# FFN weight pipeline: one low-part tile moved from GpSimd to VectorE, block-sum waits moved to the consumers that need them, and the FFN step order retimed

A Trainium2 kernel in raw Bass, reviewed for correctness before it was run.

## The reference

~~~python
import math
import jax, jax.numpy as jnp
from jax import lax
import numpy as np
D_MODEL = 1024
BATCH = 1
SEQ = 512
DEPTH = 2
PLE_DIM = 256
A_HEADS = 8
A_HEAD_DIM = 64
IDX_HEADS = 4
IDX_DIM = 64
TOPK_MAX = 256
B_HEADS = 8
B_NOPE = 64
B_ROPE = 32
B_V = 64
Q_LORA = 384
KV_LORA = 256
C_CH = 512
CONV_W = 31
N_BRANCH = 3
BRANCH_W = 512
FF = (8 * D_MODEL + 3 * 256 - 1) // (3 * 256) * 256
ROPE_THETA = 10000.0
Q_BLOCK = 128
LN_EPS = 1e-5
RMS_EPS = 1e-6
ALPHA = (2 * DEPTH) ** 0.25
OUT_SCALE = (8 * DEPTH) ** -0.25
IN_SIZES = (A_HEADS * A_HEAD_DIM, A_HEAD_DIM, A_HEAD_DIM,
            IDX_HEADS * IDX_DIM, IDX_DIM, IDX_HEADS,
            Q_LORA, KV_LORA, B_ROPE,
            2 * C_CH,
            N_BRANCH * D_MODEL)
IN_SPLITS = tuple(int(v) for v in np.cumsum(IN_SIZES)[:-1])
N_IN = int(sum(IN_SIZES))
kernel_name = "hybrid_dsa_mla_conformer_deepnorm"
def layer_norm(x, g, b):
    xf = x.astype(jnp.float32)
    mu = xf.mean(-1, keepdims=True)
    var = jnp.square(xf - mu).mean(-1, keepdims=True)
    return ((xf - mu) * lax.rsqrt(var + LN_EPS) * g + b).astype(x.dtype)
def rms_norm(x, g):
    xf = x.astype(jnp.float32)
    return (xf * lax.rsqrt(jnp.mean(xf * xf, -1, keepdims=True) + RMS_EPS) * g).astype(x.dtype)
def rope_tables(positions, dim):
    inv = 1.0 / (ROPE_THETA ** (jnp.arange(0, dim, 2, dtype=jnp.float32) / dim))
    ang = positions.astype(jnp.float32)[..., None] * inv
    return jnp.cos(ang), jnp.sin(ang)
def apply_rope(x, cos, sin):
    shp = cos.shape[:2] + (1,) * (x.ndim - 3) + cos.shape[-1:]
    c, s = cos.reshape(shp), sin.reshape(shp)
    x1, x2 = jnp.split(x.astype(jnp.float32), 2, axis=-1)
    return jnp.concatenate([x1 * c - x2 * s, x2 * c + x1 * s], axis=-1).astype(x.dtype)
def to_blocks(a, nb):
    return a.reshape((a.shape[0], nb, Q_BLOCK) + a.shape[2:]).swapaxes(0, 1)
def from_blocks(a):
    a = a.swapaxes(0, 1)
    return a.reshape((a.shape[0], a.shape[1] * a.shape[2]) + a.shape[3:])
def dsa_attention(q, k, v, q_idx, k_idx, w_idx):
    B, S, H, D = q.shape
    nb = S // Q_BLOCK
    top_k = min(TOPK_MAX, S // 4)
    scale = D ** -0.5
    kpos = jnp.arange(S)
    gather = jax.vmap(lambda t, i: t[i])
    def one_block(args):
        qb, qib, wb, i = args
        qpos = i * Q_BLOCK + jnp.arange(Q_BLOCK)
        logits = jnp.einsum('bqhd,bkd->bqhk', qib, k_idx, preferred_element_type=jnp.float32) * (IDX_DIM ** -0.5)
        score = jnp.einsum('bqh,bqhk->bqk', wb.astype(jnp.float32) * (IDX_HEADS ** -0.5), jax.nn.relu(logits))
        causal = kpos[None, :] <= qpos[:, None]
        score = jnp.where(causal[None], score, -jnp.inf)
        _, sel = lax.top_k(score, top_k)
        valid = sel <= qpos[None, :, None]
        k_sel = gather(k, sel)
        v_sel = gather(v, sel)
        s = jnp.einsum('bqhd,bqkd->bqhk', qb, k_sel, preferred_element_type=jnp.float32) * scale
        s = jnp.where(valid[:, :, None, :], s, -jnp.inf)
        pr = jax.nn.softmax(s, axis=-1)
        return jnp.einsum('bqhk,bqkd->bqhd', pr.astype(v.dtype), v_sel)
    out = lax.map(one_block, (to_blocks(q, nb), to_blocks(q_idx, nb), to_blocks(w_idx, nb), jnp.arange(nb)))
    return from_blocks(out)
def causal_attention(q, k, v):
    B, S, H, Dq = q.shape
    nb = S // Q_BLOCK
    scale = Dq ** -0.5
    kpos = jnp.arange(S)
    def one_block(args):
        qb, i = args
        qpos = i * Q_BLOCK + jnp.arange(Q_BLOCK)
        s = jnp.einsum('bqhd,bkhd->bhqk', qb, k, preferred_element_type=jnp.float32) * scale
        s = jnp.where((kpos[None, :] <= qpos[:, None])[None, None], s, -jnp.inf)
        pr = jax.nn.softmax(s, axis=-1)
        return jnp.einsum('bhqk,bkhd->bqhd', pr.astype(v.dtype), v)
    out = lax.map(one_block, (to_blocks(q, nb), jnp.arange(nb)))
    return from_blocks(out)
def conformer_conv(u, conv_w, conv_b, ln_g, ln_b):
    a, g = jnp.split(u, 2, axis=-1)
    h = a * jax.nn.sigmoid(g)
    h = lax.conv_general_dilated(h, conv_w[:, None, :].astype(h.dtype), window_strides=(1,),
                                 padding=((CONV_W - 1, 0),),
                                 dimension_numbers=('NWC', 'WIO', 'NWC'),
                                 feature_group_count=C_CH) + conv_b
    return jax.nn.silu(layer_norm(h, ln_g, ln_b))
def hybrid_layer(x, p_i, rope_a, rope_b, w_in, b_gate, q_norm_g, w_uq, kv_norm_g, w_ukv,
                 conv_w, conv_b, conv_ln_g, conv_ln_b, w_branch, w_out, ln1_g, ln1_b,
                 w_ffn_in, w_ffn_out, w_ple_gate, w_ple_proj, ln2_g, ln2_b):
    B, S, _ = x.shape
    cos_a, sin_a = rope_a
    cos_b, sin_b = rope_b
    h = x @ w_in
    qa, ka, va, qi, ki, wi, cq, ckv, kr, conv_in, gate_pre = jnp.split(h, IN_SPLITS, axis=-1)
    qa = apply_rope(qa.reshape(B, S, A_HEADS, A_HEAD_DIM), cos_a, sin_a)
    ka = apply_rope(ka, cos_a, sin_a)
    qi = apply_rope(qi.reshape(B, S, IDX_HEADS, IDX_DIM), cos_a, sin_a)
    ki = apply_rope(ki, cos_a, sin_a)
    y_a = dsa_attention(qa, ka, va, qi, ki, wi).reshape(B, S, BRANCH_W)
    qb = (rms_norm(cq, q_norm_g) @ w_uq).reshape(B, S, B_HEADS, B_NOPE + B_ROPE)
    q_nope, q_rope = jnp.split(qb, [B_NOPE], axis=-1)
    q_rope = apply_rope(q_rope, cos_b, sin_b)
    kvb = (rms_norm(ckv, kv_norm_g) @ w_ukv).reshape(B, S, B_HEADS, B_NOPE + B_V)
    k_nope, v_b = jnp.split(kvb, [B_NOPE], axis=-1)
    k_rope = apply_rope(kr, cos_b, sin_b)
    q_full = jnp.concatenate([q_nope, q_rope], axis=-1)
    k_full = jnp.concatenate([k_nope, jnp.broadcast_to(k_rope[:, :, None, :], (B, S, B_HEADS, B_ROPE))], axis=-1)
    y_b = causal_attention(q_full, k_full, v_b).reshape(B, S, BRANCH_W)
    y_c = conformer_conv(conv_in, conv_w, conv_b, conv_ln_g, conv_ln_b)
    gates = jax.nn.sigmoid(gate_pre.reshape(B, S, N_BRANCH, D_MODEL) + b_gate)
    merged = (gates[:, :, 0] * (y_a @ w_branch[0])
              + gates[:, :, 1] * (y_b @ w_branch[1])
              + gates[:, :, 2] * (y_c @ w_branch[2]))
    x = layer_norm(ALPHA * x + merged @ w_out, ln1_g, ln1_b)
    f_gate, f_up = jnp.split(x @ w_ffn_in, 2, axis=-1)
    ffn = (jax.nn.silu(f_gate) * f_up) @ w_ffn_out
    ple = jax.nn.sigmoid(x @ w_ple_gate) * (p_i @ w_ple_proj)
    return layer_norm(ALPHA * x + ffn + ple, ln2_g, ln2_b)
def setup_inputs(seed: int = 0) -> dict:
    key = jax.random.key(seed)
    ks = jax.random.split(key, 24)
    f32 = jnp.float32
    nrm = lambda k, shp, sc: jax.random.normal(k, shp, f32) * sc
    L, D = DEPTH, D_MODEL
    offset = jax.random.randint(ks[2], (BATCH, 1), 0, SEQ, dtype=jnp.int32)
    return {
        "x": nrm(ks[0], (BATCH, SEQ, D), 1.0),
        "p": nrm(ks[1], (DEPTH, BATCH, SEQ, PLE_DIM), 1.0),
        "positions": offset + jnp.arange(SEQ, dtype=jnp.int32)[None, :],
        "w_in": nrm(ks[3], (L, D, N_IN), D ** -0.5),
        "b_gate": nrm(ks[4], (L, N_BRANCH, D), 0.02),
        "q_norm_g": 1.0 + nrm(ks[5], (L, Q_LORA), 0.02),
        "w_uq": nrm(ks[6], (L, Q_LORA, B_HEADS * (B_NOPE + B_ROPE)), Q_LORA ** -0.5),
        "kv_norm_g": 1.0 + nrm(ks[7], (L, KV_LORA), 0.02),
        "w_ukv": nrm(ks[8], (L, KV_LORA, B_HEADS * (B_NOPE + B_V)), KV_LORA ** -0.5),
        "conv_w": nrm(ks[9], (L, CONV_W, C_CH), CONV_W ** -0.5),
        "conv_b": nrm(ks[10], (L, C_CH), 0.02),
        "conv_ln_g": 1.0 + nrm(ks[11], (L, C_CH), 0.02),
        "conv_ln_b": nrm(ks[12], (L, C_CH), 0.02),
        "w_branch": nrm(ks[13], (L, N_BRANCH, BRANCH_W, D), BRANCH_W ** -0.5 * OUT_SCALE),
        "w_out": nrm(ks[14], (L, D, D), D ** -0.5 * OUT_SCALE),
        "ln1_g": 1.0 + nrm(ks[15], (L, D), 0.02),
        "ln1_b": nrm(ks[16], (L, D), 0.02),
        "w_ffn_in": nrm(ks[17], (L, D, 2 * FF), D ** -0.5),
        "w_ffn_out": nrm(ks[18], (L, FF, D), FF ** -0.5 * OUT_SCALE),
        "w_ple_gate": nrm(ks[19], (L, D, D), D ** -0.5),
        "w_ple_proj": nrm(ks[20], (L, PLE_DIM, D), PLE_DIM ** -0.5 * OUT_SCALE),
        "ln2_g": 1.0 + nrm(ks[21], (L, D), 0.02),
        "ln2_b": nrm(ks[22], (L, D), 0.02),
    }
def reference(x, p, positions, w_in, b_gate, q_norm_g, w_uq, kv_norm_g, w_ukv, conv_w, conv_b,
              conv_ln_g, conv_ln_b, w_branch, w_out, ln1_g, ln1_b, w_ffn_in, w_ffn_out,
              w_ple_gate, w_ple_proj, ln2_g, ln2_b):
    rope_a = rope_tables(positions, A_HEAD_DIM)
    rope_b = rope_tables(positions, B_ROPE)
    for i in range(DEPTH):
        x = hybrid_layer(x, p[i], rope_a, rope_b, w_in[i], b_gate[i], q_norm_g[i], w_uq[i],
                         kv_norm_g[i], w_ukv[i], conv_w[i], conv_b[i], conv_ln_g[i], conv_ln_b[i],
                         w_branch[i], w_out[i], ln1_g[i], ln1_b[i], w_ffn_in[i], w_ffn_out[i],
                         w_ple_gate[i], w_ple_proj[i], ln2_g[i], ln2_b[i])
    return x
_drawn_inputs = setup_inputs
def setup_inputs(seed=0):
    import zlib
    import numpy as np
    out = dict(_drawn_inputs(seed))
    spreads = {}
    factors = {'b_gate': 8.0,
     'q_norm_g': 8.0,
     'w_uq': 3.286,
     'kv_norm_g': 8.0,
     'conv_b': 8.0,
     'conv_ln_g': 8.0,
     'conv_ln_b': 8.0}
    for name, (base, spread) in spreads.items():
        noise = np.random.default_rng([zlib.crc32(name.encode()), seed]).standard_normal(out[name].shape)
        drawn = base * np.exp(spread * noise) if base else spread * noise
        out[name] = __import__('jax').numpy.asarray(drawn.astype(out[name].dtype))
    for name, factor in factors.items():
        out[name] = (out[name] * factor).astype(out[name].dtype)
    return out
~~~

## The kernel before

This version passed the check below.

Parts that the change does not touch are left out, as marked.

~~~python
from contextlib import ExitStack
import numpy as np
import concourse.bass as bass
from concourse import mybir
ALU = mybir.AluOpType
ACT = mybir.ActivationFunctionType
F32 = mybir.dt.float32
F32R = mybir.dt.float32r
I32 = mybir.dt.int32
P = 128
D = 1024
S = 512
L = 2
NT = S // P
DK = D // P
PLE = 256
AH, AD = 8, 64
IH, ID = 4, 64
TOPK = min(256, S // 4)
BH, BN, BR, BV = 8, 64, 32, 64
BQ = BN + BR
QL, KVL = 384, 256
CC, CW = 512, 31
CK = CC // P
FF = (8 * D + 3 * 256 - 1) // (3 * 256) * 256
FK = FF // P
THETA = 10000.0
LN_EPS, RMS_EPS = 1e-5, 1e-6
ALPHA = float((2 * L) ** 0.25)
assert TOPK == P
C_QA = 0
C_KA = C_QA + AH * AD
C_VA = C_KA + AD
C_QI = C_VA + AD
C_KI = C_QI + IH * ID
C_WI = C_KI + ID
C_CQ = C_WI + IH
C_CKV = C_CQ + QL
C_KR = C_CKV + KVL
C_CA = C_KR + BR
C_CG = C_CA + CC
C_GATE = C_CG + CC
N_IN = C_GATE + 3 * D
NEG = -1e30
TAKEN = -3e38
TOKEN_GROUPS = [("idx", 452, 2, 4), ("cq", 416, 2, 4), ("ckv", 256, 4, 2), ("qa", 512, 2, 4)]
TOKEN_GROUPS += [("uq", 384, 2, 2)] * 2 + [("ukv", 512, 2, 1)] * 2
GROUP_K = {"idx": DK, "cq": DK, "ckv": DK, "qa": DK, "uq": QL // P, "ukv": KVL // P}
OUTS = NT * len(TOKEN_GROUPS)
G_KI, G_KA, G_VA, G_WI = 256, 320, 384, 448
T_CONV = 14
T_U = T_CONV + 4
T_GATE = T_U + 6 + 4
GATES = 3 * DK
T_BR = T_GATE + GATES
T_OUT = T_BR + 12
T_PP = T_OUT + DK
T_R = T_PP + 4
NR, NG = 2, DK // 2
NS = NG + FK - NR
T_S = T_R + 2 * NR
T_FO = T_S + 2 * NS
PARTS = -(-FK // DK)
TILES = T_FO + PARTS * DK
assert TILES % 4 == 0
TILE = 1024
LEAD = 3
WS = 4
STAT = (0, 6)
FILL, FILL_BANK = ((3, 0, 0), (6, 3, 9)), (7, 4)
FIRST = 452
POOL_OUT = (7, 6)
OUT_ORDER = (0, 1, 7, 2, 6, 3, 4, 5)
EARLY = 2
SQUARES_AT = {4 * PARTS + 1: (0, 1), 4 * PARTS + 2: (2,), 5 * PARTS: (3, 4), 6 * PARTS: (5,), 7 * PARTS: (6,)}
IN_BANK = 5
TOTAL_BANK = (6, 5)
START = 1
# ... lines 79 to 83 left out
NPAR = _at
HALVED = PAR["gq"]
UNITS = 2 * AH * NT
GATE_ORDER = ([(0, n) for n in range(DK)] + [(2, n) for n in range(4)] + [(1, n) for n in range(DK)]
              + [(2, n) for n in range(4, DK)])
TURN_LAG, VALUE_LAG, NORM_LAG = 2, 3, 4
SLOTS = UNITS + VALUE_LAG
PREP = {4 * h - 3: ("B", h) for h in range(1, BH)}
PREP |= {UNITS // 2 + 8 * p - 3: ("A", p) for p in range(AH // 2)}
HEADS = UNITS // NT
PT = 3 * P
Y_SPLIT = {57 + c: c for c in range(4)}
KA_SLOT = 8
SELECT_ROUNDS, SELECT_FRONT = TOPK // 8, 12
SELECT = [(k, part, qt) for k in range(SELECT_ROUNDS) for part in range(2) for qt in range(NT - 1, 0, -1)]
SELECT_LATE = SELECT[6 * SELECT_FRONT:]
LATE_SLOT = 2
KEEP_SLOT = LATE_SLOT + len(SELECT_LATE) // 2
POOL_TAPS = 14
POOL_TAPS_AT = {T_GATE + LEAD + n: range(2 * n, 2 * n + 2) for n in range(POOL_TAPS // 2)}
V_LOW_AT = {T_GATE + LEAD + n: h for h, n in enumerate((2, 3, 5, 6, 7, 9, 10), 1)}
KA_LOW_AT = T_GATE + LEAD + POOL_TAPS // 2
CONV_ORDER = (1, 0, 2, 3)
TAPS = [(j, k) for j in CONV_ORDER for k in range(POOL_TAPS if j == 0 else 0, CW)]
# ... lines 108 to 113 left out
CONV_ADD_AT = {1: T_GATE + 17, 2: T_GATE + 21, 3: T_BR + 2}
SWISH_AT = {3: (0, 1, 2), 4: (3, 4)}
# ... lines 116 to 146 left out
STEPS = attention_steps()
TURN_AT, LOW_AT, BANK_AT = {}, {}, {}
# ... lines 149 to 157 left out
BANKED = list(BANK_AT)
TURNS, LOWS = len(TURN_AT), len(LOW_AT)
# ... lines 160 to 167 left out
HALF = S // 2
HT = TILE // 2
RING = 2 * WS
KH = DK // 2
FFN_UNITS = []
# ... lines 173 to 176 left out
UNIT_AT = {u: i for i, u in enumerate(FFN_UNITS)}
NU = len(FFN_UNITS)
LOW_UNITS = [u for u in FFN_UNITS if u[0] not in ("a11", "a12", "a22")]
LOW_UNIT_AT = {u: i for i, u in enumerate(LOW_UNITS)}
NLOW = len(LOW_UNITS)
PRODUCT = {"a11": ("x", 0, 0), "a12": ("x", KH, 0), "s4": ("x", KH, HALF), "s1": ("t", 0, 0), "s3": ("t", 1, 0),
           "s2": ("t", 2, 0), "a22": ("t", 3, 0)}
A_BANK, E_BANK, B_BANK, G_BANK, S1_BANK, S2_BANK, S4_BANK = (0, 1), 2, 3, 4, 5, 6, 7
R_BANKS = ((2, 3), (1, 4))
T3, T2, T4, T1 = 1, 2, 3, 0
T_MADE = {T3: 4, T2: 8, T4: 12, T1: 13}
T_ORDER = (T3, T2, T4, T1)
def ffn_steps():
    act = [(-9, ("t high", T3)), (-8.9, ("gate", 0)), (-8.8, ("t high", T2)), (-4.4, ("gate", 1)), (-1.4, ("t high", T4)),
           (1.2, ("t high", T1)), (10, ("hidden high", 0)), (17, ("hidden high", 1))]
    act += [(1.6 + 0.6 * j, ("bias", j)) for j in range(DK)]
    dve = [(-9, ("t", T3)), (-8.9, ("t", T2)), (-8.8, ("t low", T3)), (-8.7, ("t low", T2)), (-8.6, ("hidden", 0)),
           (-6, ("sum3", 0)), (-4.6, ("sum1", 0)), (-2.4, ("t", T4)), (-0.3, ("t", T1)), (-0.2, ("t low", T4)),
           (-0.1, ("t low", T1)), (1.55, ("hidden", 1)), (11, ("hidden low", 0)), (18, ("hidden low", 1))]
    pool = []
    for i, (kind, j) in enumerate(FFN_UNITS):
        act.append((i - (6 if kind in ("a12", "a22") else 5) + 0.5, ("high", i)))
        if kind not in ("a11", "a12", "a22"):
            dve.append((i - 4 + 0.5, ("low", i)))
    for j in range(NS):
        at = {kind: UNIT_AT[(kind, j)] for kind in PRODUCT}
        late = 1 if j < NG else 0
        act += [(at["a11"] + 1, ("m1", j)), (at["s3"] + 1, ("m7", j)), (at["s2"] + 1, ("u2", j)),
                (at["a12"] + 2 + late, ("th first", j)), (at["s4"] + 1, ("th second", j))]
        if j >= NG:
            act += [(at["a22"] + 3, ("high first", j)), (at["s4"] + 3, ("high second", j))]
        dve += [(at["a12"] + 1, ("c11", j)), (at["a22"] + 1, ("c21", j)), (at["s1"] + 1, ("c22", j)),
                (at["a22"] + 2 + late, ("product first", j)), (at["a22"] + 4, ("low first", j)),
                (at["s4"] + 2, ("product second", j)), (at["s4"] + 4, ("low second", j)),
                (at["s2"] - 6, ("sum2", j)), (at["a11"] - 1 + 0.6, ("sum4", j))]
        pool += [(at[kind] - 5, ("low", at[kind])) for kind in ("a11", "a12", "a22")]
        if j < NS - 1:
            at = UNIT_AT[("a11", j + 1)]
            dve += [(at - 6 if j else 0.2, ("sum3", j + 1)), (at - 4.4, ("sum1", j + 1))]
    act += [(NU - 6 + 0.6, ("tile", 0)), (NU - 4 + 0.6, ("tile", 1)), (NU - 2 + 0.6, ("tile", 2))]
    return [sorted(steps, key=lambda step: step[0]) for steps in (act, dve, pool)]
FFN_ACT, FFN_DVE, FFN_POOL = ffn_steps()
def raw_count(t):
    if t < T_S + 4:
        return t // 2 + 1
    if t < T_FO:
        return T_S // 2 + (t - T_S) // 4 + 1
    return T_S // 2 + NS // 2 + (t - T_FO) // 2 + 1
RAWS = raw_count(TILES - 1)
SCRATCH_T = 9
SCRATCH = SCRATCH_T + IH * (NT - 1)
FRONT = [("tile", t) for t in range(T_CONV)] + [("scratch", n) for n in range(4)] + [("tile", T_CONV)]
# ... lines 229 to 232 left out
CONV_PLACE = {}
# ... lines 234 to 237 left out
VS_ATTN = V_FRONT
VS_CONV = VS_ATTN + V_ATTN
VS_LN1 = VS_CONV + V_CONV
VS_FI = VS_LN1 + V_LN1
V_FI = NR + NG + 3 * (NS - NG)
VS_LN2 = VS_FI + V_FI
V_LAYER = VS_LN2 + V_LN2
# ... lines 245 to 256 left out
def build(nc, x_t, ple_t, pos, freq, weights, params, out):
    with ExitStack() as ctx:
        BASE = 2176
        def sb(name, offset, shape, dt=F32):
            return nc.alloc_sbuf_tensor_at("sb_" + name, shape, dt, offset=BASE + offset)
        def sem(name):
            return ctx.enter_context(nc.semaphore(name))
# ... lines 264 to 354 left out
        psum = ctx.enter_context(nc.psum_tensor("banks", [P, 8, 512], F32))
# ... lines 356 to 392 left out
        z_ready, x_high, x_ready, z_full = (
            sem("z_ready"), sem("x_high"), sem("x_ready"), sem("z_full"))
        mean_copied, scale_copied, centered_out, scaled_out = (
            sem("mean_copied"), sem("scale_copied"), sem("centered_out"), sem("scaled_out"))
        p_high, p_low, pp_out, gated, h_done, ffn_th, ffn_s, ffn_high = (
            sem("p_high"), sem("p_low"), sem("pp_out"), sem("gated"), sem("h_done"), sem("ffn_th"), sem("ffn_s"),
            sem("ffn_high"))
        raw2_loaded = [sem("raw2_loaded0"), sem("raw2_loaded1")]
        x_raw = sem("x_raw")
        t_made, t_high, t_low = sem("t_made"), sem("t_high"), sem("t_low")
        unit_high, unit_low, unit_used = sem("unit_high"), sem("unit_low"), sem("unit_used")
        a11_low = sem("a11_low")
        sum1, sum3, sum2, sum4 = sem("sum1"), sem("sum3"), sem("sum2"), sem("sum4")
        m1_copied, m7_copied, u2_copied = sem("m1_copied"), sem("m7_copied"), sem("u2_copied")
        c11_ready, c21_ready, c22_ready = sem("c11_ready"), sem("c21_ready"), sem("c22_ready")
        th_first, th_second, product_first, product_second, high_first, high_second = (
            sem("th_first"), sem("th_second"), sem("product_first"), sem("product_second"), sem("high_first"),
            sem("high_second"))
        vec = sem("vec")
# ... lines 412 to 439 left out
        def _(sp):
            for t in range(2):
                sp.dma_start(wraw[:, t, :], weights[t]).then_inc(raw_loaded[t], 16)
                for j in range(2 * t, DK if t else 2):
                    sp.dma_start(u[:, j], x_t[:, j]).then_inc(x_loaded[j], 16)
            sp.wait_ge(first_low, 1)
            def load(t, tile):
                sp.wait_ge(lo_ready, tile - 1)
                sp.dma_start(wraw[:, t, :], weights[bass.ds(tile, 1)].rearrange("a p n -> (a p) n")).then_inc(
                    raw_loaded[t], 16)
            def load_block(j, c, layer, tile):
                sp.wait_ge(lo_ready, tile - 3)
                loaded = (raw_loaded, raw2_loaded)[j % 2][c]
                sp.dma_start(raw_tile(j, c), weights[bass.ds(tile, 1)].rearrange("a p n -> (a p) n")).then_inc(loaded, 16)
            for layer in range(L):
                first = layer * TILES
                with sp.Fori(first // 2 + (layer == 0), (first + T_S) // 2 + 1) as m:
                    for t in range(2):
                        load(t, m * 2 + t)
                for j in range(1, NS + 1):
                    for c in range(2):
                        load_block(j, c, layer, first + T_S + 2 * j + c)
# ... lines 462 to 464 left out
            for k, j in enumerate(OUT_ORDER):
                sp.wait_ge(z_full, k + 1)
                sp.dma_start(out[:, j], u[:, j]).then_inc(out_stored, 16)
            sp.wait_ge(out_stored, 16 * DK)
        @block.gpsimd
        def _(pool):
# ... lines 471 to 475 left out
            nc.gpsimd.memset(small[:, 76:128], 0.0).then_inc(consts_ready, 1)
            pool.wait_ge(zeroed, 2)
            nc.gpsimd.affine_select(out=ident[:], in_=ident[:], compare_op=ALU.not_equal, fill=1.0, base=0,
                                    pattern=[[-1, P]], channel_multiplier=1).then_inc(consts_ready, 1)
            nc.gpsimd.affine_select(out=causal[:, S - P:S], in_=causal[:, S - P:S], compare_op=ALU.is_ge, fill=NEG,
                                    base=0, pattern=[[-1, P]], channel_multiplier=1).then_inc(consts_ready, 1)
            def low(t, first):
                pool.wait_ge(hi_ready, first + (t + 1))
                nc.gpsimd.tensor_tensor(wl[:, t % WS, :], wraw[:, t % 2, :], wh[:, t % WS, :].bitcast(F32),
                                        ALU.subtract).then_inc(lo_ready, 1)
            pool.wait_ge(hi_ready, 1)
            nc.gpsimd.tensor_tensor(wl[:, 0, FIRST:TILE], wraw[:, 0, FIRST:TILE], wh[:, 0, FIRST:TILE].bitcast(F32),
                                    ALU.subtract).then_inc(lo_ready, 1)
            for k in range(1, WS):
                low(k, 0)
            def tiles(layer, a, b):
                with pool.Fori(layer * TILES // WS + a // WS, layer * TILES // WS + b // WS) as i:
                    for k in range(WS):
                        low(k, i * WS)
            def tap(layer, k):
                product, acc, h, w = yb[:, 2], yb[:, 3], hconv[:, 0, k:k + S], column("cw", k)
                at = layer * (POOL_TAPS - 1) + k
                if k == 0:
                    pool.wait_ge(conv_in, layer * CK + 1)
                    nc.gpsimd.tensor_scalar(acc, h, w, column("cb", 0), ALU.mult, ALU.add).then_inc(tapped, 1)
                    return
                pool.wait_ge(tapped, layer * POOL_TAPS + k)
                nc.gpsimd.tensor_scalar(product, h, w, None, ALU.mult).then_inc(product_ready, 1)
                pool.wait_ge(product_ready, at)
                nc.gpsimd.tensor_tensor(acc, acc, product, ALU.add).then_inc(tapped, 1)
            def add_blocks(total, block, layer, j, ready, base, done):
                pool.wait_ge(ready, base + (j + 1))
                if j > 1:
                    pool.wait_ge(done, layer * (CK - 1) + (j - 1))
                nc.gpsimd.tensor_tensor(total[:], block(0) if j == 1 else total[:], block(j), ALU.add).then_inc(done, 1)
            for layer in range(L):
# ... lines 512 to 514 left out
                for t in range(T_GATE, T_OUT):
# ... lines 516 to 518 left out
                    if t in V_LOW_AT:
                        n = V_LOW_AT[t]
                        pool.wait_ge(v_high, layer * BH + (n + 1))
                        nc.gpsimd.tensor_tensor(ukv_r[:, :, n * P + BN:n * P + P], ukv[:, :, n * P + BN:n * P + P],
                                                ukv_r[:, :, n * P:n * P + BN].bitcast(F32),
                                                ALU.subtract).then_inc(v_low, 1)
                    if t == KA_LOW_AT + 1:
                        pool.wait_ge(selected, layer * (NT - 1) + (NT - 1))
                        for qt in range(1, NT):
                            span = slice(wide(qt), wide(qt) + width(qt))
                            nc.gpsimd.tensor_scalar(keep_bias[:, span], work[:, span], -2e38, NEG, ALU.is_gt,
                                                    ALU.mult).then_inc(keep_ready, 1)
                    if t == KA_LOW_AT:
                        pool.wait_ge(ka_high, layer + 1)
                        nc.gpsimd.tensor_tensor(ka_l[:], ka_t[:], ka_h[:].bitcast(F32),
                                                ALU.subtract).then_inc(ka_ready, 1)
                        pool.wait_ge(va_high, layer + 1)
                        nc.gpsimd.tensor_tensor(idx_r[:, :, G_VA:G_VA + AD], h_idx[:, :, G_VA:G_VA + AD],
                                                idx_r[:, :, G_VA - AD:G_VA].bitcast(F32),
# ... lines 538 to 541 left out
                    if t == T_BR + 1:
                        for c in range(4):
                            pool.wait_ge(y_high, layer * 12 + (c + 1))
                            nc.gpsimd.tensor_tensor(yl[1][:, c], yb[:, c], yh[1][:, c].bitcast(F32),
                                                    ALU.subtract).then_inc(yb_low, 1)
                    if t == T_BR + 3:
                        for j in range(1, CK):
                            add_blocks(csq_sum, lambda j: csq[:, j], layer, j, squared_c, layer * CK, csq_added)
                pool.sem_inc(passed, 1)
                tiles(layer, T_OUT, T_S)
                for _, (what, n) in FFN_POOL:
                    kind, j = FFN_UNITS[n]
                    pool.wait_ge(unit_high, layer * NU + (n + 1))
                    if kind != "a11":
                        pool.wait_ge(sum4, layer * NS + (j + 1))
                    nc.gpsimd.tensor_tensor(ring(wl, n), raw_unit(kind, j), ring(wh, n).bitcast(F32),
                                            ALU.subtract).then_inc(a11_low if kind == "a11" else lo_ready, 1)
                tiles(layer, T_FO, TILES)
            pool.wait_ge(u_ready, L * 16 + 2)
            pool.wait_ge(mean_copied, 1)
            for j in POOL_OUT:
                nc.gpsimd.tensor_tensor(u[:, j], u[:, j], sq[1][:, 0], ALU.subtract).then_inc(centered_out, 1)
            pool.wait_ge(scale_copied, 1)
            for k, j in enumerate(POOL_OUT):
                pool.wait_ge(centered_out, k + 1)
                nc.gpsimd.tensor_tensor(u[:, j], u[:, j], sq[1][:, 1], ALU.mult).then_inc(scaled_out, 1)
        def logit(n):
# ... lines 569 to 580 left out
        def _(act):
# ... lines 582 to 587 left out
            nc.scalar.activation(warm, eps_ln, ACT.Copy).then_inc(warmed, 1)
            def high(t, first):
                act.wait_ge(tile_used, first + (max(t - WS + 1, 0) + START))
                act.wait_ge(raw_loaded[t % 2], 16 * (first // TILES * RAWS + raw_count(t)))
                nc.scalar.activation(wh[:, t % WS, :], wraw[:, t % 2, :], ACT.Copy).then_inc(hi_ready, 1)
            def gate(t, first, bank, dst, bias, done):
                act.wait_ge(tile_used, first + (t + 1 + START))
                nc.scalar.activation(dst, psum[:, bank, :], ACT.Tanh, scale=0.5, bias=bias).then_inc(done, 1)
            def attention(layer, first):
                units, turns = layer * UNITS, layer * TURNS
                def arrived(kind, n, part=""):
                    act.wait_ge(turned, turns + (TURN_AT[(kind, n, part)] + 1))
                def rope_keys():
# ... lines 601 to 714 left out
            for layer in range(L):
# ... lines 716 to 840 left out
                def ffn(what, n):
                    at = layer * NS
                    used = layer * NU + 1
                    if what == "high":
                        kind, j = FFN_UNITS[n]
                        if n < RING:
                            act.wait_ge(tile_used, first + (T_R + n // 2 + 1 + START))
                        else:
                            act.wait_ge(unit_used, used + (n - RING))
                        if kind in ("a11", "a12", "a22"):
                            c = 0 if kind == "a12" else 1
                            if j % 2:
                                act.wait_ge(raw2_loaded[c], 16 * (layer * NS // 2 + (j + 1) // 2))
                            else:
                                act.wait_ge(raw_loaded[c], 16 * (layer * RAWS + raw_count(T_S + 2 * j + c)))
                        else:
                            act.wait_ge({"s1": sum1, "s2": sum2, "s3": sum3, "s4": sum4}[kind], at + (j + 1))
                        nc.scalar.activation(ring(wh, n), raw_unit(kind, j), ACT.Copy).then_inc(unit_high, 1)
                    elif what == "tile":
                        act.wait_ge(unit_used, used + (NU - RING + 2 * n + 1))
# ... lines 861 to 863 left out
                    elif what == "t high":
                        act.wait_ge(t_made, layer * T_MADE[T1] + T_MADE[n])
                        nc.scalar.activation(t_hi[:, n], t_raw[:, n], ACT.Copy,
                                             scale=-1.0 if n in (T2, T4) else 1.0).then_inc(t_high, 1)
                    elif what == "bias":
                        act.wait_ge(x_ready, layer * 16 + (DK + n + 1))
                        act.wait_ge(t_made, layer * T_MADE[T1] + T_MADE[T1])
                        nc.scalar.activation(u[:, n], u[:, n], ACT.Identity, bias=column("l1b", n)).then_inc(x_raw, 1)
                    elif what == "gate":
# ... lines 873 to 876 left out
                    elif what == "m1":
                        act.wait_ge(unit_used, used + UNIT_AT[("a11", n)])
                        if at + n > 0:
                            act.wait_ge(c11_ready, at + n)
# ... lines 881 to 886 left out
                    elif what == "u2":
                        act.wait_ge(unit_used, used + UNIT_AT[("s2", n)])
                        if at + n > 0:
                            act.wait_ge(c21_ready, at + n)
# ... lines 891 to 896 left out
                    elif what == "th second" and n < NG:
                        act.wait_ge(c22_ready, at + (n + 1))
                        act.wait_ge(unit_used, used + UNIT_AT[("s4", n)])
                        nc.scalar.activation(psum[:, A_BANK[n % 2], :], psum[:, A_BANK[n % 2], :], ACT.Tanh,
                                             scale=0.5).then_inc(th_second, 1)
                    elif what == "th first":
                        act.wait_ge(c11_ready, at + (n + 1))
                        if n == NG:
                            act.wait_ge(h_done, layer * FK + NR)
                        nc.scalar.activation(th_half[0], psum[:, G_BANK, 0:HALF], ACT.Tanh,
                                             scale=0.5).then_inc(th_first, 1)
                    elif what == "high first":
                        act.wait_ge(product_first, at + (n + 1))
                        if n == NS - 2:
                            act.wait_ge(lo_ready, first + (T_S + 2 * NS - 1))
                        nc.scalar.activation(hh[:, n - NG + NR, 0:HALF], psum[:, G_BANK, 0:HALF], ACT.Copy,
                                             scale=-0.5).then_inc(high_first, 1)
                    elif what == "th second":
                        act.wait_ge(unit_used, used + UNIT_AT[("s4", n)])
                        nc.scalar.activation(th_half[1], psum[:, A_BANK[n % 2], 0:HALF], ACT.Tanh,
                                             scale=0.5).then_inc(th_second, 1)
                    elif what == "high second":
                        act.wait_ge(product_second, at + (n + 1))
                        nc.scalar.activation(hh[:, n - NG + NR, HALF:S], psum[:, A_BANK[n % 2], 0:HALF], ACT.Copy,
                                             scale=-0.5).then_inc(high_second, 1)
                def high_tile(t):
                    act.wait_ge(raw_loaded[t % 2], 16 * (layer * RAWS + raw_count(t)))
                    nc.scalar.activation(wh[:, t % WS, :], wraw[:, t % 2, :], ACT.Copy).then_inc(hi_ready, 1)
                high(T_R + LEAD, first)
                for _, (what, n) in FFN_ACT:
# ... lines 927 to 953 left out
                        ins.then_inc(z_full, 1)
        @block.tensor
        def _(pe):
            def three(out, wh_, wl_, xh_, xl_, start, stop, onto=False):
                nc.tensor.matmul(out, wh_, xh_, start=start, stop=False, skip_group_check=onto)
                nc.tensor.matmul(out, wh_, xl_, start=False, stop=False, skip_group_check=onto)
                return nc.tensor.matmul(out, wl_, xh_, start=False, stop=stop, skip_group_check=onto)
            def arrived(t, first):
                pe.wait_ge(lo_ready, first + (t + 1))
            def project(t, first, src_h, src_l, nk, outs, ready=None, ks=None):
                ks = range(nk) if ks is None else ks
                arrived(t, first)
                n = len(outs) * P
                h = wh[:, t % WS, 0:nk * n].rearrange("p (k n) -> p k n", k=nk)
                lw = wl[:, t % WS, 0:nk * n].rearrange("p (k n) -> p k n", k=nk)
                for c, bank in enumerate(outs):
                    for k in ks:
                        if ready is not None and c == 0:
                            ready(k)
                        last = three(psum[:, bank, :], h[:, k, c * P:c * P + P], lw[:, k, c * P:c * P + P],
                                     src_h[:, k], src_l[:, k], k == 0, k == nk - 1)
# ... lines 975 to 1142 left out
            def norm(layer, n, before=None, between=None):
# ... lines 1144 to 1160 left out
                pe.wait_ge(diag_ready, layer * 2 + (n + 1))
                nc.tensor.matmul(scale, ones_d[:], sums[n][:, 1], start=True, stop=True).then_inc(spread, 1)
                if layer < L - 1 or n == 0:
                    fill(FILL[n][2], FILL_BANK[n])
# ... lines 1165 to 1184 left out
            for layer in range(L):
# ... lines 1186 to 1205 left out
                pe.wait_ge(masked, layer * UNITS + UNITS)
                nc.tensor.matmul(psum[:, 0, :], ones_d[:], conv_sum[:], start=True, stop=True).then_inc(stat_ready, 1)
                for q in range(12):
                    br = (1, 0, 2)[q // 4]
# ... lines 1210 to 1213 left out
                    if q == 2:
                        pe.wait_ge(csq_added, layer * (CK - 1) + (CK - 1))
                        nc.tensor.matmul(psum[:, 1, :], ones_d[:], csq_sum[:], start=True,
                                         stop=True).then_inc(stat_ready, 1)
                    if q == 4:
                        pe.wait_ge(y_low, layer * 8 + 4)
# ... lines 1220 to 1224 left out
                def merged_block(kk):
                    pe.wait_ge(merged_low, layer * DK + (kk + 1))
                def side_by_side(t, bank, src_h, src_l, ready):
                    for c in range(2):
                        arrived(t + c, first)
# ... lines 1230 to 1247 left out
                norm(layer, 0, lambda: embedding(0, 0, layer, first), lambda: embedding(0, 1, layer, first))
                for q in range(1, 4):
                    for c in range(2):
                        embedding(q, c, layer, first)
                def x_block(kk):
                    pe.wait_ge(x_ready, layer * 16 + (DK + kk + 1))
                side_by_side(T_R, R_BANKS[0][0], xh, xl, x_block)
                pe.wait_ge(pp_out, layer * DK + DK)
                for c in range(2):
                    project(T_R + 2 + c, first, xh, xl, DK, [R_BANKS[1][c]])
                def unit(i):
                    kind, j = FFN_UNITS[i]
                    at = layer * NS + j
                    source, k0, token = PRODUCT[kind]
                    if kind in ("a12", "a22"):
                        arrived(T_S + 2 * j + (kind == "a22"), first)
                    elif kind == "a11":
                        pe.wait_ge(a11_low, at + 1)
                    else:
# ... lines 1267 to 1307 left out
                for j in range(DK):
                    pe.wait_ge(u_ready, layer * 16 + (DK + j + 1))
                    if j < 2:
                        pe.wait_ge((c21_ready, c11_ready)[j], layer * NS + NS)
                    for part in range(PARTS):
                        pe.wait_ge(h_done, layer * FK + min(DK * (part + 1), FK))
# ... lines 1314 to 1320 left out
        def _(dve):
# ... lines 1322 to 1342 left out
            for j in range(DK):
                dve.wait_ge(x_high, j + 1)
                v.tensor_tensor(xl[:, j], u[:, j], xh[:, j].bitcast(F32), ALU.subtract).then_inc(x_ready, 1)
            dve.wait_ge(tables_in, 32)
            ang = rope_tmp[:, 0, 64:256].rearrange("p (t f) -> p t f", t=NT)
# ... lines 1348 to 1600 left out
            for layer in range(L):
# ... lines 1602 to 1756 left out
                dve.wait_ge(pp_out, layer * DK + DK)
                def ffn(what, n):
                    at = layer * NS
                    used = layer * NU + 1
                    if what == "low":
                        kind, j = FFN_UNITS[n]
                        dve.wait_ge(unit_high, layer * NU + (n + 1))
                        v.tensor_tensor(ring(wl, n), raw_unit(kind, j), ring(wh, n).bitcast(F32),
                                        ALU.subtract).then_inc(unit_low, 1)
                    elif what == "t" and n == T3:
                        for k in range(KH):
                            v.scalar_tensor_tensor(t_raw[:, T3, k], u[:, KH + k, last_half], bias_step[:, k:k + 1],
                                                   u[:, k, last_half], ALU.add, ALU.subtract).then_inc(t_made, 1)
                    elif what == "t" and n == T2:
                        dve.wait_ge(t_made, made + T_MADE[T3])
                        for k in range(KH):
                            v.scalar_tensor_tensor(t_raw[:, T2, k], u[:, k, first_half], column("l1b", k),
                                                   t_raw[:, T3, k], ALU.add, ALU.add).then_inc(t_made, 1)
                    elif what == "t" and n == T4:
                        dve.wait_ge(t_made, made + T_MADE[T2])
                        for k in range(KH):
                            v.scalar_tensor_tensor(t_raw[:, T4, k], u[:, KH + k, first_half], column("l1b", KH + k),
                                                   t_raw[:, T2, k], ALU.add, ALU.subtract).then_inc(t_made, 1)
                    elif what == "t" and n == T1:
                        v.tensor_tensor(t_raw[:, T1], u[:, 0:KH, first_half], u[:, 0:KH, last_half],
# ... lines 1782 to 1790 left out
                    elif what == "hidden":
# ... lines 1792 to 1794 left out
                        steps.wait()
                        dve.wait_ge(tile_used, first + (T_R + 2 * n + 2 + START))
                        v.tensor_tensor(tc, tc, psum[:, R_BANKS[n][1], :], ALU.mult).then_inc(ffn_s, 1)
                    elif what == "hidden low":
                        dve.wait_ge(ffn_high, layer * NR + (n + 1))
                        v.scalar_tensor_tensor(hl[:, n, :], th[:, n, :], 0.5, hh[:, n, :].bitcast(F32), ALU.mult,
                                               ALU.subtract).then_inc(h_done, 1)
                    elif what == "sum3":
                        i, j = UNIT_AT[("s3", n)], n
                        for c in range(2):
                            if j % 2:
                                dve.wait_ge(raw2_loaded[c], 16 * (layer * NS // 2 + (j + 1) // 2))
                            else:
                                dve.wait_ge(raw_loaded[c], 16 * (layer * RAWS + raw_count(T_S + 2 * j + c)))
                        if i < RING:
                            dve.wait_ge(tile_used, first + (T_R + i // 2 + 1 + START))
                        else:
                            dve.wait_ge(unit_used, used + (i - RING))
                        v.tensor_tensor(raw_unit("s3", j), raw_unit("a11", j), raw_unit("a21", j),
                                        ALU.add).then_inc(sum3, 1)
                    elif what == "sum1":
                        if n >= 1:
                            dve.wait_ge(unit_low, layer * NLOW + (LOW_UNIT_AT[("s1", n - 1)] + 1))
                        v.tensor_tensor(raw_unit("s1", n), raw_unit("a22", n), raw_unit("a21", n),
                                        ALU.add).then_inc(sum1, 1)
                    elif what == "sum2":
                        dve.wait_ge(sum1, at + (n + 1))
                        if n >= 1:
                            dve.wait_ge(unit_low, layer * NLOW + (LOW_UNIT_AT[("s2", n - 1)] + 1))
                            dve.wait_ge(sum4, at + n)
                        v.tensor_tensor(raw_unit("s2", n), raw_unit("s1", n), raw_unit("a11", n),
                                        ALU.add).then_inc(sum2, 1)
                    elif what == "sum4":
                        dve.wait_ge(sum2, at + (n + 1))
                        if n >= 1:
                            dve.wait_ge(unit_low, layer * NLOW + (LOW_UNIT_AT[("s4", n - 1)] + 1))
                        v.tensor_tensor(raw_unit("s4", n), raw_unit("s2", n), raw_unit("a12", n),
                                        ALU.add).then_inc(sum4, 1)
                    elif what == "c11":
                        dve.wait_ge(unit_used, used + UNIT_AT[("a12", n)])
# ... lines 1835 to 1881 left out
                        dve.wait_ge((th_first, th_second)[c], at + (n + 1))
                        steps.done(v.scalar_tensor_tensor(g, th_half[c], 1.0, g, ALU.add, ALU.mult))
                        steps.wait()
                        dve.wait_ge((c21_ready, c22_ready)[c], at + (n + 1))
                        v.tensor_tensor(g, g, up_half[c], ALU.mult).then_inc((product_first, product_second)[c], 1)
                    elif what == "low first":
                        dve.wait_ge(high_first, layer * (NS - NG) + (n - NG + 1))
                        if n == NS - 2:
                            dve.wait_ge(lo_ready, first + (T_S + 2 * NS))
                        k = n - NG + NR
                        steps.done(v.scalar_tensor_tensor(hl[:, k, 0:HALF], psum[:, G_BANK, 0:HALF], -0.5,
                                                          hh[:, k, 0:HALF].bitcast(F32), ALU.mult, ALU.subtract))
                    elif what == "low second":
                        dve.wait_ge(high_second, layer * (NS - NG) + (n - NG + 1))
                        k = n - NG + NR
                        v.scalar_tensor_tensor(hl[:, k, HALF:S], psum[:, A_BANK[n % 2], 0:HALF], -0.5,
                                               hh[:, k, HALF:S].bitcast(F32), ALU.mult, ALU.subtract).then_inc(h_done, 1)
                for _, (what, n) in FFN_DVE:
                    ffn(what, n)
# ... lines 1901 to 1903 left out
                steps.end("V_LN2", V_LN2 - (len(POOL_OUT) if layer == L - 1 else 0))
def padded(tiles):
    return np.concatenate([tiles, np.zeros(tiles.shape[:2] + (TILE - tiles.shape[2],), tiles.dtype)], axis=2)
def token_tiles(w, ncol, nk):
    k = w.shape[0] // P
    rows = np.zeros((k // nk, P, nk, TILE // nk), w.dtype)
# ... lines 1910 to 1949 left out
_OUT = (P, DK, S)
def kernel(x, p, positions, w_in, b_gate, q_norm_g, w_uq, kv_norm_g, w_ukv, conv_w, conv_b, conv_ln_g, conv_ln_b,
# ... lines 1952 to 1979 left out
    args = [nc.dram_tensor(n, a.shape, mybir.dt.from_np(a.dtype), kind="ExternalInput").ap()
            for n, a in arrays.items()]
    args.append(nc.dram_tensor("out", _OUT, F32, kind="ExternalOutput").ap())
# ... lines 1983 to 1987 left out
~~~

## The change

The change shortens the start of the seven-product FFN and relieves GpSimd there. VectorE computes the low half of the last tile before the FFN blocks and signals `r_low`. GpSimd then passes that on as one `lo_ready` count. GpSimd no longer waits for `sum4` before splitting a12 and a22. That wait moves to the SP reloads and to the hidden-state writes that reuse the raw blocks, and several early VectorE and ScalarE steps are reordered.

~~~diff
--- before.py
+++ after.py
@@ -186,14 +186,15 @@
 T3, T2, T4, T1 = 1, 2, 3, 0
 T_MADE = {T3: 4, T2: 8, T4: 12, T1: 13}
 T_ORDER = (T3, T2, T4, T1)
 def ffn_steps():
-    act = [(-9, ("t high", T3)), (-8.9, ("gate", 0)), (-8.8, ("t high", T2)), (-4.4, ("gate", 1)), (-1.4, ("t high", T4)),
+    act = [(-9, ("t high", T3)), (-8.9, ("t high", T2)), (-8.8, ("gate", 0)), (-4.4, ("gate", 1)), (-1.4, ("t high", T4)),
            (1.2, ("t high", T1)), (10, ("hidden high", 0)), (17, ("hidden high", 1))]
     act += [(1.6 + 0.6 * j, ("bias", j)) for j in range(DK)]
-    dve = [(-9, ("t", T3)), (-8.9, ("t", T2)), (-8.8, ("t low", T3)), (-8.7, ("t low", T2)), (-8.6, ("hidden", 0)),
-           (-6, ("sum3", 0)), (-4.6, ("sum1", 0)), (-2.4, ("t", T4)), (-0.3, ("t", T1)), (-0.2, ("t low", T4)),
-           (-0.1, ("t low", T1)), (1.55, ("hidden", 1)), (11, ("hidden low", 0)), (18, ("hidden low", 1))]
+    dve = [(-9, ("t", T3)), (-8.95, ("t", T2)), (-8.9, ("tile low", T_R + 3)), (-8.8, ("t low", T3)),
+           (-8.7, ("t low", T2)), (-8.6, ("hidden", 0)), (-6, ("sum3", 0)), (-4.6, ("sum1", 0)), (-3.9, ("sum4", 0)),
+           (-1.4, ("t", T4)), (-0.3, ("t", T1)), (-0.2, ("t low", T4)), (-0.1, ("t low", T1)), (1.55, ("hidden", 1)),
+           (11, ("hidden low", 0)), (18, ("hidden low", 1))]
     pool = []
     for i, (kind, j) in enumerate(FFN_UNITS):
         act.append((i - (6 if kind in ("a12", "a22") else 5) + 0.5, ("high", i)))
         if kind not in ("a11", "a12", "a22"):
@@ -206,14 +207,16 @@
         if j >= NG:
             act += [(at["a22"] + 3, ("high first", j)), (at["s4"] + 3, ("high second", j))]
         dve += [(at["a12"] + 1, ("c11", j)), (at["a22"] + 1, ("c21", j)), (at["s1"] + 1, ("c22", j)),
                 (at["a22"] + 2 + late, ("product first", j)), (at["a22"] + 4, ("low first", j)),
-                (at["s4"] + 2, ("product second", j)), (at["s4"] + 4, ("low second", j)),
-                (at["s2"] - 6, ("sum2", j)), (at["a11"] - 1 + 0.6, ("sum4", j))]
+                (at["s4"] + 2, ("product second", j)), (at["s4"] + (3 if late else 4), ("low second", j)),
+                (at["s2"] - 6, ("sum2", j))]
+        if j:
+            dve.append((at["a11"] - 1 + 0.6, ("sum4", j)))
         pool += [(at[kind] - 5, ("low", at[kind])) for kind in ("a11", "a12", "a22")]
         if j < NS - 1:
             at = UNIT_AT[("a11", j + 1)]
-            dve += [(at - 6 if j else 0.2, ("sum3", j + 1)), (at - 4.4, ("sum1", j + 1))]
+            dve += [(at - 6 if j else 1.56, ("sum3", j + 1)), (at - 4.4, ("sum1", j + 1))]
     act += [(NU - 6 + 0.6, ("tile", 0)), (NU - 4 + 0.6, ("tile", 1)), (NU - 2 + 0.6, ("tile", 2))]
     return [sorted(steps, key=lambda step: step[0]) for steps in (act, dve, pool)]
 FFN_ACT, FFN_DVE, FFN_POOL = ffn_steps()
 def raw_count(t):
@@ -398,8 +401,9 @@
             sem("p_high"), sem("p_low"), sem("pp_out"), sem("gated"), sem("h_done"), sem("ffn_th"), sem("ffn_s"),
             sem("ffn_high"))
         raw2_loaded = [sem("raw2_loaded0"), sem("raw2_loaded1")]
         x_raw = sem("x_raw")
+        r_low = sem("r_low")
         t_made, t_high, t_low = sem("t_made"), sem("t_high"), sem("t_low")
         unit_high, unit_low, unit_used = sem("unit_high"), sem("unit_low"), sem("unit_used")
         a11_low = sem("a11_low")
         sum1, sum3, sum2, sum4 = sem("sum1"), sem("sum3"), sem("sum2"), sem("sum4")
@@ -448,8 +452,10 @@
                 sp.dma_start(wraw[:, t, :], weights[bass.ds(tile, 1)].rearrange("a p n -> (a p) n")).then_inc(
                     raw_loaded[t], 16)
             def load_block(j, c, layer, tile):
                 sp.wait_ge(lo_ready, tile - 3)
+                if j >= 2:
+                    sp.wait_ge(sum4, layer * NS + (j - 1))
                 loaded = (raw_loaded, raw2_loaded)[j % 2][c]
                 sp.dma_start(raw_tile(j, c), weights[bass.ds(tile, 1)].rearrange("a p n -> (a p) n")).then_inc(loaded, 16)
             for layer in range(L):
                 first = layer * TILES
@@ -547,14 +553,16 @@
                     if t == T_BR + 3:
                         for j in range(1, CK):
                             add_blocks(csq_sum, lambda j: csq[:, j], layer, j, squared_c, layer * CK, csq_added)
                 pool.sem_inc(passed, 1)
-                tiles(layer, T_OUT, T_S)
+                tiles(layer, T_OUT, T_R)
+                for t in range(T_R, T_S - 1):
+                    low(t, first)
+                pool.wait_ge(r_low, layer + 1)
+                pool.sem_inc(lo_ready, 1)
                 for _, (what, n) in FFN_POOL:
                     kind, j = FFN_UNITS[n]
                     pool.wait_ge(unit_high, layer * NU + (n + 1))
-                    if kind != "a11":
-                        pool.wait_ge(sum4, layer * NS + (j + 1))
                     nc.gpsimd.tensor_tensor(ring(wl, n), raw_unit(kind, j), ring(wh, n).bitcast(F32),
                                             ALU.subtract).then_inc(a11_low if kind == "a11" else lo_ready, 1)
                 tiles(layer, T_FO, TILES)
             pool.wait_ge(u_ready, L * 16 + 2)
@@ -908,8 +916,9 @@
                     elif what == "high first":
                         act.wait_ge(product_first, at + (n + 1))
                         if n == NS - 2:
                             act.wait_ge(lo_ready, first + (T_S + 2 * NS - 1))
+                            act.wait_ge(sum4, layer * NS + NS)
                         nc.scalar.activation(hh[:, n - NG + NR, 0:HALF], psum[:, G_BANK, 0:HALF], ACT.Copy,
                                              scale=-0.5).then_inc(high_first, 1)
                     elif what == "th second":
                         act.wait_ge(unit_used, used + UNIT_AT[("s4", n)])
@@ -959,11 +968,12 @@
                 nc.tensor.matmul(out, wh_, xl_, start=False, stop=False, skip_group_check=onto)
                 return nc.tensor.matmul(out, wl_, xh_, start=False, stop=stop, skip_group_check=onto)
             def arrived(t, first):
                 pe.wait_ge(lo_ready, first + (t + 1))
-            def project(t, first, src_h, src_l, nk, outs, ready=None, ks=None):
+            def project(t, first, src_h, src_l, nk, outs, ready=None, ks=None, waits=True):
                 ks = range(nk) if ks is None else ks
-                arrived(t, first)
+                if waits:
+                    arrived(t, first)
                 n = len(outs) * P
                 h = wh[:, t % WS, 0:nk * n].rearrange("p (k n) -> p k n", k=nk)
                 lw = wl[:, t % WS, 0:nk * n].rearrange("p (k n) -> p k n", k=nk)
                 for c, bank in enumerate(outs):
@@ -1253,9 +1263,11 @@
                     pe.wait_ge(x_ready, layer * 16 + (DK + kk + 1))
                 side_by_side(T_R, R_BANKS[0][0], xh, xl, x_block)
                 pe.wait_ge(pp_out, layer * DK + DK)
                 for c in range(2):
-                    project(T_R + 2 + c, first, xh, xl, DK, [R_BANKS[1][c]])
+                    if c == 1:
+                        pe.wait_ge(r_low, layer + 1)
+                    project(T_R + 2 + c, first, xh, xl, DK, [R_BANKS[1][c]], waits=c == 0)
                 def unit(i):
                     kind, j = FFN_UNITS[i]
                     at = layer * NS + j
                     source, k0, token = PRODUCT[kind]
@@ -1762,8 +1774,12 @@
                         kind, j = FFN_UNITS[n]
                         dve.wait_ge(unit_high, layer * NU + (n + 1))
                         v.tensor_tensor(ring(wl, n), raw_unit(kind, j), ring(wh, n).bitcast(F32),
                                         ALU.subtract).then_inc(unit_low, 1)
+                    elif what == "tile low":
+                        dve.wait_ge(hi_ready, first + (n + 1))
+                        v.tensor_tensor(wl[:, n % WS, :], wraw[:, n % 2, :], wh[:, n % WS, :].bitcast(F32),
+                                        ALU.subtract).then_inc(r_low, 1)
                     elif what == "t" and n == T3:
                         for k in range(KH):
                             v.scalar_tensor_tensor(t_raw[:, T3, k], u[:, KH + k, last_half], bias_step[:, k:k + 1],
                                                    u[:, k, last_half], ALU.add, ALU.subtract).then_inc(t_made, 1)
@@ -1887,8 +1903,9 @@
                     elif what == "low first":
                         dve.wait_ge(high_first, layer * (NS - NG) + (n - NG + 1))
                         if n == NS - 2:
                             dve.wait_ge(lo_ready, first + (T_S + 2 * NS))
+                            dve.wait_ge(sum4, layer * NS + NS)
                         k = n - NG + NR
                         steps.done(v.scalar_tensor_tensor(hl[:, k, 0:HALF], psum[:, G_BANK, 0:HALF], -0.5,
                                                           hh[:, k, 0:HALF].bitcast(F32), ALU.mult, ALU.subtract))
                     elif what == "low second":
~~~

## The check

The check is the build for the chip, then a run in the instruction-level simulator with its race detector on. The run must end, and the outputs must be finite and agree with the reference within bounds. The ways it can end:

A. it passes
B. a data race: two accesses to the same memory (SBUF, PSUM or DRAM) that nothing orders, a PSUM bank conflict among them
C. a semaphore race: a wait that different increments can meet, or an increment or clear that is not ordered with a wait and can change what the wait sees
D. deadlock or hang: instructions wait on each other for ever, whether the build finds the cycle, the simulator stops, or the run times out
E. NaN or inf turns up in an output or on the way
F. wrong values: finite, but they differ from the reference by more than the check allows
G. a read of memory that was never written or still holds another tile's data, or an access out of bounds
H. the build refuses the kernel: no space, an operand or instruction that the hardware rules do not allow, or a check of the builder such as low-precision accumulation
I. the chip stops the program with an error

## The review, before the run

**Tile numbers.** T_OUT = 64, T_R = 76, T_S = 80, NS = 24. `tiles(layer, T_OUT, T_R)` covers whole groups of four. `range(T_R, T_S - 1)` adds 76, 77 and 78. The `sem_inc` stands for tile 79, so `lo_ready` still reaches first+80.

**Tile 79 on VectorE.**
- It waits `hi_ready, first + (n + 1)` = first+80, so raw and high parts are present.
- `high(79)` already waited for slot 3 to be used, so writing `wl[:, 3]` is ordered.
- PE waits `r_low, layer + 1` before that project. The high part is covered transitively.
- SP refills `wraw[1]` with tile 81 only at `lo_ready` ≥ first+80, which needs the relay. Safe.

**Least trusted place: `pool.sem_inc(lo_ready, 1)`.**
- The preceding `low(78)` may still be running. `r_low` depends on `high(79)`, whose raw load needs only `lo_ready` ≥ first+78, so tile 77.
- No semaphore orders completion of `low(78)` before the relay. If the increment overtakes it, `lo_ready` ≥ first+79 is met early.
- PE would then read `wl[:, 2]`, and SP would load tile 80 over `wraw[0]`, while GpSimd still uses both.
- The Trainium skill's PSUM page warns that an increment on a sequencer-only instruction is not a completion signal.
- Against this, every `lo_ready` increment still comes from GpSimd in program order. The tile-79 load starts after `low(77)` and is followed by a copy and a subtract, so `low(78)` very likely finishes first. The passing version already uses `pool.sem_inc(passed, 1)`. Whether the detector separates the relay from completion order decides between A and C.

**Raw block reuse.**
- `load_block(j)` overwrites block j−2. Its new wait, `sum4, layer * NS + (j - 1)`, is exactly completion of sum4(j−2).
- sum3, sum1 and sum2 of that block precede it on VectorE. ScalarE and GpSimd reads are covered by the old `lo_ready` wait.
- j = 1 uses raw2, last read in the previous layer. j = 24 waits for sum4(22).
- Block 23 shares space with the last hidden slots. Both `n == NS - 2` branches now add `sum4, layer * NS + NS`, replacing what `lo_ready` used to imply.

**Order on VectorE.**
- sum4(0) at −3.9 waits for sum2(0), placed at `at["s2"] - 6`. sum2 must follow sum1(0) at −4.6, so s2 is at least unit 2. Unit 2 gives −4.0, just before −3.9. A later s2 would deadlock, but the chosen constant fits unit 2. The unit list is not shown.
- sum3(1) at 1.56 must precede sum1(1), which relies on its load wait. With a11(1) at unit 6, sum1(1) is at 1.6.
- T order stays T3, T2, T4, T1, so the `T_MADE` counts hold. "t high" T4 on ScalarE waits only for VectorE steps that need earlier ScalarE steps.
- Swapping "gate 0" and "t high" T2 makes no cycle. VectorE reaches `tile low` without needing gate 0, and PE needs only `r_low`.
- Gate "low second" at s4+3 still follows "product second" at s4+2.

**Ring slots.** GpSimd's low writes still wait `unit_high`, which follows the `unit_used` or `tile_used` wait on ScalarE.

**Build.** `first` in the GpSimd loop must be defined in lines not shown. One more semaphore is added. Shapes and dtypes copy the existing `low`.

**Numerics.** The same subtraction runs on another engine, and the order of sums is unchanged. The s4 buffer is written earlier. Its address is not shown, but its first write still follows the `pp_out` wait that ends the embedding phase.

Chances: A 0.52, B 0.12, C 0.20, D 0.06, E 0.01, F 0.02, G 0.02, H 0.04, I 0.01.

Forecast: A

## The result

The version failed with a semaphore race.

~~~text
SemaphoreRace: Pool (I-803) increments semaphore 103:lo_ready from 79 to 80 and is not ordered after SP (I-23517)'s wait for it >= 79, which can be met by Pool (I-801) (incremented it to 79) and also by this update: on hardware the wait may pass after either.
~~~

## The repair

A later version passed the same check. Against the failing version:

~~~diff
--- before.py
+++ after.py
@@ -552,19 +552,21 @@
                                                     ALU.subtract).then_inc(yb_low, 1)
                     if t == T_BR + 3:
                         for j in range(1, CK):
                             add_blocks(csq_sum, lambda j: csq[:, j], layer, j, squared_c, layer * CK, csq_added)
                 pool.sem_inc(passed, 1)
                 tiles(layer, T_OUT, T_R)
                 for t in range(T_R, T_S - 1):
                     low(t, first)
                 pool.wait_ge(r_low, layer + 1)
-                pool.sem_inc(lo_ready, 1)
+                pool.wait_ge(lo_ready, first + (T_S - 1))
+                for _ in range(1):
+                    pool.sem_inc(lo_ready, 1)
                 for _, (what, n) in FFN_POOL:
                     kind, j = FFN_UNITS[n]
                     pool.wait_ge(unit_high, layer * NU + (n + 1))
                     nc.gpsimd.tensor_tensor(ring(wl, n), raw_unit(kind, j), ring(wh, n).bitcast(F32),
                                             ALU.subtract).then_inc(a11_low if kind == "a11" else lo_ready, 1)
                 tiles(layer, T_FO, TILES)
             pool.wait_ge(u_ready, L * 16 + 2)
             pool.wait_ge(mean_copied, 1)
             for j in POOL_OUT:
@@ -857,18 +859,20 @@
                             act.wait_ge(unit_used, used + (n - RING))
                         if kind in ("a11", "a12", "a22"):
                             c = 0 if kind == "a12" else 1
                             if j % 2:
                                 act.wait_ge(raw2_loaded[c], 16 * (layer * NS // 2 + (j + 1) // 2))
                             else:
                                 act.wait_ge(raw_loaded[c], 16 * (layer * RAWS + raw_count(T_S + 2 * j + c)))
                         else:
                             act.wait_ge({"s1": sum1, "s2": sum2, "s3": sum3, "s4": sum4}[kind], at + (j + 1))
+                            if kind == "s2" and j == 0:
+                                act.wait_ge(sum4, at + 1)
                         nc.scalar.activation(ring(wh, n), raw_unit(kind, j), ACT.Copy).then_inc(unit_high, 1)
                     elif what == "tile":
                         act.wait_ge(unit_used, used + (NU - RING + 2 * n + 1))
                         if n == 0:
                             act.sem_inc(hi_ready, 2 * NS)
                         high_tile(T_FO + n)
                     elif what == "t high":
                         act.wait_ge(t_made, layer * T_MADE[T1] + T_MADE[n])
                         nc.scalar.activation(t_hi[:, n], t_raw[:, n], ACT.Copy,
~~~

## Which parts matter

Each of these was run through the same check:

- only the part of the repair at lines 561 to 561 (from `pool.sem_inc(lo_ready, 1)`) of the failing version: failed with a data race ("PsumBankConflict: PSUM bank conflict (core 0): Activation READ(banks) and the earlier DVE READ(banks) both use PSUM bank 6, partitions 0-31, and nothing orders them: the earlier instruction is DVE instruction #763 and engine Activation is only synchronized with DVE instructions through #762. Two engines may not access one 2048-byte PSUM bank within the same 32-partition quadrant at the same time, reads included and whether or not their bytes overlap (here partitions 0-127 on DVE and 0-127 on Activation): the bank is one single-ported RAM per partition an")
- only the part of the repair at lines 866 to 866 (from `nc.scalar.activation(ring(wh, n), raw_unit(kind, j), ACT.Copy).then_in`) of the failing version: failed with a semaphore race, as before

## Why

**The fault.** Tile 79's `lo_ready` count no longer comes from a GpSimd subtraction. It comes from these lines:

`pool.wait_ge(r_low, layer + 1)`
`pool.sem_inc(lo_ready, 1)`

In layer 0, `first` is 0, T_R is 76 and T_S is 80. The loop `range(T_R, T_S - 1)` runs `low` for 76, 77 and 78. `low(78)` raises `lo_ready` from 78 to 79 when its subtraction completes, which fits Pool (I-801). The `sem_inc` raises it from 79 to 80, which is Pool (I-803).

SP's `load` waits `lo_ready, tile - 1`, so its wait for 79 belongs to tile 80. (`load_block` for tile 82 also waits for 79, but only after `load` has waited for 80 for tile 81.) The tile-80 load overwrites `wraw[:, 0, :]`, which `low(78)` reads.

The `sem_inc` waits only for `r_low`. `r_low` follows `hi_ready` 80 and the load of tile 79, and that load needed only `lo_ready` ≥ 78. Nothing in this chain includes completion of `low(78)`. The explicit increment can therefore land before the subtraction's own increment. The value 79 may then come from either, which is what the message says.

In the version before, tile 79's count was the completion of another Pool subtraction, and that version passed. So two nearby increments alone were not the trouble. Handing the last one to a separate increment instruction, with no wait for the one before it, was.

**The repair, first part.** It adds `pool.wait_ge(lo_ready, first + (T_S - 1))` before the increment. Pool now issues it only after the count has reached 79, so after `low(78)` has completed. Only `low(78)` can then meet a wait for 79. The run of this part alone no longer reports the semaphore race. This is a real cure, because it adds the missing order. `for _ in range(1):` runs its body once and orders nothing; it was not run separately.

**The repair, second part.** The run with only the first part ends in a PSUM bank conflict on bank 6, so the change held a second fault. The second part alone leaves the semaphore race as before, so it does not touch the reported fault.

The added line makes ScalarE's copy of `raw_unit("s2", 0)` wait for sum4(0). Earlier the order was:

- ScalarE copied s2.
- VectorE's `low` for s2 waited for `unit_high`.
- sum4(0), which reads s2, came later on VectorE.

The change moved sum4(0) to −3.9, ahead of that `low` (s2 is unit 2, so its place is −1.5). Of VectorE's sums, ScalarE's copy waited only for sum2. sum2(0), at −4.0, is directly before sum4(0), which fits "synchronized with DVE instructions through #762" and a conflicting #763. `S2_BANK` is 6.

The definition of `raw_unit` is left out, so placing s2 in bank 6 is inferred from the repair, the adjacency and that constant. The runs do not settle it directly. They do settle that both parts are needed to pass.

## On a chip

The order is really missing: the Trainium skill's PSUM page says an increment on a sequencer-only instruction is not a completion signal, so SP could overwrite `wraw[0]`, or PE read `wl[:, 2]`, before `low(78)` finished. The tile-79 load, copy and subtraction would probably take time enough to hide it, so wrong values might be only occasional; no hardware run is shown. The second fault, two engines reading one bank and quadrant at once, raises a hardware error and spoils data according to the same page.

## The review in hindsight

The review named the cause and forecast another letter. It put the least trust in `pool.sem_inc(lo_ready, 1)`, gave the right chain and both consequences, and then set them aside.

The step that went wrong is "every `lo_ready` increment still comes from GpSimd in program order", followed by "`low(78)` very likely finishes first". The first ignores the completion rule cited in the point just before it. The second is a timing estimate where only an ordering counts. The precedent `pool.sem_inc(passed, 1)` is not comparable: it does not raise `lo_ready` or, in the lines shown, any count that the subtractions raise. With nothing that orders `low(78)` before the increment, C was the letter to choose.

The review also missed the second fault. It checked where sum4(0) falls on VectorE, at −3.9, but not what the move did to ScalarE's copy of s2. Of VectorE's sums, the shown lines make that copy wait on `sum2` only, and the `low` for s2 that used to stand between the two reads now comes after sum4. That s2 lies in PSUM rests on a definition left out, but the lost ordering was visible.

## What to carry to other kernels

When a count that came from completing instructions is partly replaced by an explicit `sem_inc`, and a wait can be met by either, check that the same engine first has a wait or an explicit drain that holds it until the earlier increments have landed; program order on the engine is not enough. Do not close such a doubt with an estimate of which finishes first. When a step is moved earlier in a schedule, list every other engine that reads or writes the same buffer, or in PSUM the same bank, and find the wait that ordered the two, because two engines' accesses to one PSUM bank and quadrant must be ordered even when both are reads. After one race is cured, look for a second one in the same change.
